# Two-layer conditioned transformer trunk: gated linear recurrence, windowed attention, feed-forward blocks

A Trainium2 kernel in raw Bass, and a series of changes to it. Each change is traced through the code, then its result is given.

The kernel keeps the activations `X` in SBUF and streams 204 weight tiles through three `WR` slots. The scalar engine rounds each tile to `WH`, the vector engine forms the remainder `WL`, and the tensor engine sums three float32r products per block into the PSUM slots. Layer 0 mixes tokens with a gated recurrence whose in-chunk scores are built level by level in `MA` and taken into `PS` under `masks`; layer 1 uses attention with rotary embedding and a sink column. After the first 16, modulation pieces arrive in four `AR` buffers between the weight tiles. Each engine runs its own program, and counted semaphores such as `w_in_done`, `w_hi_done`, `w_split`, `tile_done` and `scores_read` order them.

## The inputs

The reference program's inputs, by name, type and shape:

~~~text
x: float32 [1, 512, 1024]
c: float32 [1, 1024]
ctx: float32 [1, 256, 1024]
c_ctx: float32 [1024]
ada_w: float32 [2, 1024, 6144]
ada_b: float32 [2, 6144]
norm1_g: float32 [2, 1024]
norm2_g: float32 [2, 1024]
ffn_w_up: float32 [2, 1024, 5632]
ffn_conv_w: float32 [2, 3, 3, 2816]
ffn_conv_b: float32 [2, 2816]
ffn_w_down: float32 [2, 2816, 1024]
hg_w_in: float32 [1, 1024, 5120]
hg_lb_logits: float32 [3, 1024]
hg_norm_g: float32 [1, 128]
hg_w_out: float32 [1, 1024, 1024]
at_w_qkv: float32 [1, 1024, 1536]
at_b_qkv: float32 [1, 1536]
at_sink: float32 [1, 16]
at_w_out: float32 [1, 1024, 1024]
rt_w_in: float32 [0, 1024, 6144]
rt_decay_exp: float32 [0, 2, 4]
rt_w_out: float32 [0, 2048, 1024]
rw_mix: float32 [0, 6, 1024]
rw_w_rkv: float32 [0, 3, 1024, 1024]
rw_w0: float32 [0, 2, 1024]
rw_w1: float32 [0, 2, 1024, 64]
rw_w2: float32 [0, 2, 64, 1024]
rw_a0: float32 [0, 2, 1024]
rw_a1: float32 [0, 2, 1024, 64]
rw_a2: float32 [0, 2, 64, 1024]
rw_g1: float32 [0, 1024, 160]
rw_g2: float32 [0, 160, 1024]
rw_k_k: float32 [0, 1024]
rw_k_a: float32 [0, 1024]
rw_r_k: float32 [0, 16, 64]
rw_ln_w: float32 [0, 1024]
rw_ln_b: float32 [0, 1024]
rw_w_out: float32 [0, 1024, 1024]
final_norm_g: float32 [1024]
~~~

## The kernel

This version passes the check below. Parts that the changes do not touch are left out, as marked.

~~~python
from contextlib import ExitStack
import concourse.bass as bass
from concourse import mybir
F32 = mybir.dt.float32
F32R = mybir.dt.float32r
BF16 = mybir.dt.bfloat16
U8 = mybir.dt.uint8
ALU = mybir.AluOpType
ACT = mybir.ActivationFunctionType
AX = mybir.AxisListType
P = 128
D = 1024
KC = D // P
CTX, LAT = 256, 512
TOK = CTX + LAT
NCH = TOK // P
CCH = CTX // P
FF = 2816
FC = FF // P
GROUPS = (8, 8, 6)
HEADS = 8
GRID_H, GRID_W = LAT // 64, 64
EPS = 1e-6
LEVELS = 7
AT_SCALE = 64 ** -0.5
FWD = list(range(NCH))
BWD = list(range(CCH - 1, -1, -1)) + list(range(NCH - 1, CCH - 1, -1))
assert sum(GROUPS) == FC
PC0, PL0, PE0 = 512 - CTX, 512, 512 + LAT
HG0, HG1 = 128, 128 + TOK
HG_HALVES = [(slice(HG0, 512), slice(0, 384)), (slice(512, HG1), slice(384, TOK))]
T_HG, T_HGO = 0, 5 * HEADS
T_FF0 = T_HGO + KC
FF_TILES = 2 * FC + len(GROUPS) * KC
T_AT = T_FF0 + FF_TILES
T_ATO = T_AT + 12
T_FF1 = T_ATO + KC
TILES = T_FF1 + FF_TILES
ADA_GROUPS = 24
ADA_FIRST = 4
NB = 3
AHEAD = 2
SH1, SC1, G1, SH2, SC2, G2 = range(6)
SMALL = {}
_at = 0
for _n, _w in (("c", 2 * KC), ("ada_b", 96), ("n1", 16), ("n2", 16), ("conv", 10 * (2 * FC + 1)),
               ("lb", 24), ("hgn", 1), ("bqkv", 12), ("sink", 16), ("fin", 8)):
    SMALL[_n] = (_at, _at + _w)
    _at += _w
NSMALL = _at
class Tally:
    def __init__(self, base=0):
        self.n = base
    def add(self, n=1):
        self.n += n
        return self
    def now(self, back=0):
        return self.n - back
    def some(self, back=0):
        return self.n - back > 0
    def times(self, m, plus):
        return m * self.n + plus
    def half(self, back=0, unit=1):
        return unit * ((self.n - back + 1) // 2)
def trunk(nc, small_in, x_in, ada_in, w_in, ident_in, masks_in, rope_in, rot_in, tri_in, out):
    ctx = ExitStack()
    with ctx:
        def sb(name, shape, dt=F32, scope=ctx):
            return scope.enter_context(nc.sbuf_tensor(name, shape, dt))
        def sem(name):
            return ctx.enter_context(nc.semaphore(name))
        X = sb("X", [P, KC, TOK])
        with ExitStack() as s:
            PT = [[sb(f"PT{i}{b}", [P, 4, 4, P], F32, s) for b in range(2)] for i in range(2)]
            PT5 = [sb(f"PT5{i}", [P, 4, 2, P], F32, s) for i in range(2)]
            PB = [sb(f"PB{i}", [P, 5 * P + 1], F32, s) for i in range(3)]
        HH = sb("HH", [P, KC, TOK], F32R)
        HL = sb("HL", [P, KC, TOK], F32R)
        Y = sb("Y", [P, KC, TOK])
        with ExitStack() as s:
            WR = [sb(f"WR{i}", [P, KC, P], F32, s) for i in range(NB)]
        WL = [sb(f"WL{i}", [P, KC, P], F32R) for i in range(NB)]
        WH = [sb(f"WH{i}", [P, KC, P], F32R) for i in range(NB)]
        with ExitStack() as s:
            rope = sb("rope", [P, 2, LAT], F32, s)
            PB += [sb(f"PB{i}", [P, 5 * P + 1], F32, s) for i in range(3, 7)]
        AR = [sb(f"ada_raw{i}", [P, 2, 512]) for i in range(4)]
        ident = sb("ident", [P, P])
        ones = sb("ones", [P, 1])
        eps_t = sb("eps_t", [P, 1])
        sqrt_set = sb("sqrt_set", [P, 1])
        masks = sb("masks", [P, LEVELS + 1, P], U8)
        small = sb("small", [P, NSMALL])
        sig_c = sb("sig_c", [P, KC, 2])
        silu_w = sb("silu_w", [P, KC, 32])
        fold = sb("fold", [P, 2])
        ada = sb("ada", [P, 96, 2])
        coef = sb("coef", [P, KC, 2])
        lbt = sb("lbt", [P, 4, HEADS])
        oml = sb("oml", [P, HEADS])
        lbv = sb("lbv", [P, HEADS])
        std6 = sb("std6", [P, NCH])
        rstd6 = sb("rstd6", [P, NCH])
        cw = [sb(f"cw{i}", [P, 10]) for i in range(2)]
        def part(name):
            a, b = SMALL[name]
            return small[:, a:b]
# ... lines 108 to 117 left out
        with ExitStack() as s:
            FD = [sb(f"FD{i}", [P, 2, TOK], F32, s) for i in range(2)]
            KK = [sb(f"KK{i}", [P, 2, TOK], F32, s) for i in range(2)]
            QQ = [sb(f"QQ{i}", [P, 2, TOK], F32, s) for i in range(2)]
            Q = sb("Q", [P, TOK], F32, s)
            VT = sb("VT", [P, TOK], F32, s)
            V = sb("V", [P, TOK], F32, s)
            RF = sb("RF", [P, TOK], F32, s)
            RB = sb("RB", [P, TOK], F32, s)
            PS = sb("PS", [P, TOK], F32, s)
            SF = sb("SF", [P, NCH - 1, P], F32, s)
            SB = sb("SB", [P, NCH - 1, P], F32, s)
            KL = [sb(f"KL{i}", [P, TOK], F32, s) for i in range(2)]
        with ExitStack() as s:
            GH = sb("GH", [P, max(GROUPS), TOK], F32R, s)
            GL = sb("GL", [P, max(GROUPS), TOK], F32R, s)
            UW = (GRID_H + 2) * (GRID_W + 2)
            UP = [sb(f"UP{i}", [P, UW + CTX + 2], F32, s) for i in range(2)]
            ACC = [sb(f"ACC{i}", [P, TOK], F32, s) for i in range(2)]
            row2 = sb("row2", [P, 512], F32, s)
        with ExitStack() as s:
            KH = [sb(f"KH{i}", [P, TOK], F32R, s) for i in range(2)]
            KO = [sb(f"KO{i}", [P, TOK], F32R, s) for i in range(2)]
            QH = [sb(f"QH{i}", [P, 4, LAT], F32R, s) for i in range(2)]
            QO = [sb(f"QO{i}", [P, 4, LAT], F32R, s) for i in range(2)]
            AVT = sb("AVT", [P, TOK], F32, s)
            AV = [sb(f"AV{i}", [P, NCH, P], F32, s) for i in range(2)]
            KX = sb("KX", [P, CTX], F32, s)
            RAW = [sb(f"RAW{i}", [P, LAT], F32, s) for i in range(2)]
            ROT = sb("ROT", [P, LAT], F32, s)
# ... lines 148 to 155 left out
        SLOT = [ctx.enter_context(nc.psum_tensor(f"slot{i}", [P, 1024], F32)) for i in range(2)]
        MA = ctx.enter_context(nc.psum_tensor("MA", [P, 1024], F32))
        MB = ctx.enter_context(nc.psum_tensor("MB", [P, 1024], F32))
        LAT_SLOTS = [t[:, a:a + LAT] for t in (SLOT[0], SLOT[1], MA) for a in (0, 512)]
        NS = len(LAT_SLOTS)
        mask_stage = Y[:, 6:8, :].rearrange("p c t -> p (c t)")[:, 0:(LEVELS + 1) * P]
        SQ = [Y[:, 0, :], Y[:, 1, :]]
        SSQ = Y[:, 2, :]
        NT = [Y[:, 3, :], Y[:, 4, :]]
# ... lines 165 to 199 left out
        BACK, FORE = 0, 1
        def ada_row(n):
            return row0 if n < ADA_FIRST else RB if n < ADA_FIRST + HEADS else row2
        def of_level(t, at, tokens, s):
            whole = t[:, :, :]
            return bass.AP(whole.tensor, whole.offset + at, [list(whole.ap[0]), [2 * s, tokens // (2 * s)], [TOK + s, 2], [1, s]])
        def half(t, plane, s, which):
            return t[:, plane, :].rearrange("p (n two s) -> p n two s", two=2, s=s)[:, :, which, :]
        def total(t, plane, s, which):
            return half(t, plane, s, which)[:, :, 0:1]
        def spread_totals(t, plane, s, which):
            return total(t, plane, s, which).to_broadcast([P, TOK // (2 * s), s])
        def padded(u):
            return u[:, 0:UW].rearrange("p (h w) -> p h w", w=GRID_W + 2), u[:, UW:]
        def window(bi):
            first = max(bi - 1, 0)
            return first, min(bi + 1, LAT // P - 1) - first + 1
        UNITS = [(i, bi, r, half) for i in range(2) for bi in range(LAT // P) for r in range(4) for half in range(2)]
        PAIRS = len(UNITS) // 2
        BLOCKS = PAIRS // 4
        LEAD = 2
        NPB = len(PB)
        def chunks(u):
            return 2 + window(UNITS[u][1])[1]
        def fifths(u):
            return sum(1 for j in range(0, u, 4) if chunks(j) == 5)
        def spans(layer_tokens):
            lat = (slice(PL0, PE0), slice(CTX, TOK), 0)
            return [(slice(PC0, PL0), slice(0, CTX), 1), lat] if layer_tokens == TOK else [lat]
        def pieces_after():
            after, n, t = {}, 4 * ADA_FIRST, 5
# ... lines 231 to 245 left out
        PIECES = pieces_after()
        block = ctx.enter_context(nc.Block())
        @block.sync
        def _(sp):
            sp.dma_start(small[:, :], small_in).then_inc(small_in_done, 16)
            sp.dma_start(ident[:, :], ident_in).then_inc(ident_in_done, 16)
            sp.dma_start(X[:, :, :], x_in).then_inc(x_in_done, 16)
            for i in range(4):
                sp.dma_start(AR[i][:, :, :], ada_in[i].rearrange("p (f o) -> p f o", f=2)).then_inc(ada0_in[0], 16)
            for g in range(1, ADA_FIRST):
                sp.dma_start(AD0[:, 4 * g - 4:4 * g, :, :], ada_in[4 * g:4 * g + 4].rearrange("n p (f o) -> p n f o", f=2)).then_inc(ada0_in[g], 16)
            sp.dma_start(mask_stage, masks_in).then_inc(masks_in_done, 16)
            n = 4 * ADA_FIRST
            def load_piece(n):
                i = n - 4 * ADA_FIRST
                if i >= 4:
                    sp.wait_ge(pair_used, i // 2 - 1)
                sp.dma_start(AR[i % 4][:, :, :], ada_in[n].rearrange("p (f o) -> p f o", f=2)).then_inc(piece_in[i % 4], 16)
            for t in range(TILES):
                if t >= NB:
                    sp.wait_ge(tile_done, t - NB + 1)
                sp.dma_start(WR[t % NB][:, :, :], w_in[t]).then_inc(w_in_done[t % NB], 16)
                for _ in range(PIECES.get(t, 0)):
                    load_piece(n)
                    n += 1
                if t == T_AT + 2:
                    for s in range(2):
                        sp.wait_ge(evacuated[s], T_AT // 2)
                    sp.dma_start(rope[:, :, :], rope_in).then_inc(rope_done, 16)
                    sp.dma_start(rotm[:, :], rot_in).then_inc(rope_done, 16)
                    sp.dma_start(tri[:, :, :], tri_in).then_inc(rope_done, 16)
            for c in range(KC):
                sp.wait_ge(out_scaled, c + 1)
                sp.dma_start(out[:, c, :], Y[:, c, CTX:TOK]).then_inc(out_sent, 16)
            sp.wait_ge(out_sent, 16 * KC)
        @block.gpsimd
        def _(pool):
            def split_heads():
                pool.wait_ge(tile_done, T_HGO)
                for h in range(HEADS - 1):
                    pool.wait_ge(y_ready, h + 1)
                    pool.tensor_scalar(HH[:, h, :], Y[:, h, :], 1.0, 0.0, ALU.mult, ALU.add).then_inc(early_hi, 1)
                    pool.wait_ge(early_hi, h + 1)
                    pool.tensor_tensor(HL[:, h, :], Y[:, h, :], HH[:, h, :].bitcast(F32), ALU.subtract).then_inc(early_lo, 1)
# ... lines 290 to 302 left out
            def scaled_probs(u):
                n = chunks(u) * P
                pool.wait_ge(rden_ready, u + 1)
                pool.tensor_scalar(PB[u % NPB][:, 0:n], PB[u % NPB][:, 0:n], rden[u % 4][:, :], 1.0, ALU.mult, ALU.mult).then_inc(probs_scaled, 1)
# ... lines 307 to 309 left out
        def _(pe):
            mm = nc.tensor.matmul
            turn = nc.tensor.transpose
            tile, rows, pieces, stats, sums, parts = Tally(), Tally(), Tally(), Tally(), Tally(), Tally()
            def chunk(c):
                return slice(PC0 + c * P, PC0 + (c + 1) * P)
            def begin_tile(s):
                assert tile.now() % 2 == s
                tile.add()
                pe.wait_ge(w_split, tile.now())
                if tile.some(2):
                    pe.wait_ge(evacuated[s], tile.half(2))
            def products(s, half, k, hi, lo, kn=KC, hg=False):
                po, to = HG_HALVES[half] if hg else spans(TOK)[half][:2]
                w = tile.now(1) if (tile.now(1)) % 2 == s else tile.now(2)
                mm(SLOT[s][:, po], WH[w % NB][:, k, :], hi[:, k, to], start=(k == 0), stop=False)
                mm(SLOT[s][:, po], WH[w % NB][:, k, :], lo[:, k, to], start=False, stop=False)
                last = mm(SLOT[s][:, po], WL[w % NB][:, k, :], hi[:, k, to], start=False, stop=(k == kn - 1))
                if half == 1 and k == kn - 1:
                    last.then_inc(tile_done, 1)
            def both_halves(s, k, hi, lo, kn=KC):
                w = tile.now(1) if (tile.now(1)) % 2 == s else tile.now(2)
                for part, (wt, x) in enumerate(((WH, hi), (WH, lo), (WL, hi))):
                    for po, to, _ in spans(TOK):
                        last = mm(SLOT[s][:, po], wt[w % NB][:, k, :], x[:, k, to], start=(k == 0 and part == 0), stop=(k == kn - 1 and part == 2))
                if k == kn - 1:
                    last.then_inc(tile_done, 1)
            def half_tile(s, half, hi, lo, kn=KC, hg=False):
                for k in range(kn):
                    products(s, half, k, hi, lo, kn, hg)
# ... lines 340 to 349 left out
            def full_tile(s, tokens, hi, lo, kn=KC, hg=False):
                begin_tile(s)
                if tokens == TOK and not hg:
                    for k in range(kn):
                        both_halves(s, k, hi, lo, kn)
# ... lines 355 to 358 left out
            def third_tile(tokens, hg=False):
                begin_tile(0)
                for k in range(KC):
                    if tokens == TOK and not hg:
                        both_halves(0, k, HH, HL)
                    else:
                        for half in range(2) if tokens == TOK else (1,):
                            products(0, half, k, HH, HL, hg=hg)
            def more_tiles(pairs, tokens, hi, lo, kn=KC):
                for _ in range(pairs):
                    full_tile(0, tokens, hi, lo, kn)
                    full_tile(1, tokens, hi, lo, kn)
            def ada_turn():
                pe.wait_ge(ada_copied, rows.now())
                if rows.some(1):
                    pe.wait_ge(ada_ready, rows.now(1))
                for m in range(4):
                    last = mm(MB[:, 512 + 2 * m:514 + 2 * m], ada_row(rows.now(1))[:, m * P:(m + 1) * P], fold[:, :], start=True, stop=True)
                last.then_inc(ada_turned, 1)
            def ada_products(src, k):
                for f in range(4):
                    c = 2 * k + f
                    last = mm(MB[32 * f:32 * f + 32, 0:512], silu_w[:, c, :], src(f), start=(k == 0), stop=(k == 2))
                return last
            def ada_pair(k):
                i = pieces.now()
                pieces.add(2)
                for j in range(i, i + 2):
                    pe.wait_ge(piece_in[j % 4], 16 * (j // 4 + 1))
                ada_products(lambda f: AR[(i + f // 2) % 4][:, f % 2, :], k).then_inc(pair_used, 1)
                if k == 2:
                    rows.add()
            def ada_tiles(trips, tokens, hi, lo, kn=KC):
                for _ in range(trips):
                    for j in range(4):
                        begin_tile(j % 2)
                        for k in range(kn):
                            both_halves(j % 2, k, hi, lo, kn)
                            if j % 2 and k == 3:
                                ada_pair(j - 1)
                    ada_turn()
            def token_sums(src, first, dst=MA):
                stats.add()
                for c in range(first, NCH):
                    last = mm(dst[:, c:c + 1], src[:, c * P:(c + 1) * P], ones[:, :], start=True, stop=True)
                last.then_inc(ss_ready, 1)
            def spread(first):
                pe.wait_ge(rstd_ready, stats.now())
                for c in range(first, NCH):
                    last = mm(MB[:, chunk(c)], rstd6[:, c:c + 1].to_broadcast([P, P]), ident[:, :], start=True, stop=True)
                last.then_inc(rstd_spread, 1)
            def keep_busy(n):
                for _ in range(n):
                    mm(MA[:, 512:768], ident[:, :], small[:, 0:256], start=True, stop=True)
            def norm_pe(first, more=True):
                sums.add(KC - 1)
                if more:
                    keep_busy(6)
                pe.wait_ge(sq_added, sums.now())
                pe.wait_ge(ada_ready, rows.now())
                token_sums(SSQ, first)
                if more:
                    keep_busy(1)
                spread(first)
                if more:
                    keep_busy(7)
            pe.wait_ge(silu_ready, 1)
            for g in range(ADA_FIRST):
                pe.wait_ge(ada0_in[g], 16 if g else 64)
                for k in (0, 2):
                    if g == 0:
                        last = ada_products(lambda f: AR[k + f // 2][:, f % 2, :], k)
                    else:
                        last = ada_products(lambda f: AD0[:, 4 * g - 4 + k + f // 2, f % 2, :], k)
# ... lines 433 to 436 left out
                ada_turn()
                if g == ADA_FIRST - 2:
                    sums.add(KC - 1)
                    pe.wait_ge(sq_added, sums.now())
                    token_sums(SSQ, 0)
            pe.wait_ge(ada_ready, rows.now())
            spread(0)
            level, head, scored, mixed = Tally(), Tally(), Tally(), Tally()
            def level_scores(b, n):
                if n != 0:
                    level.add()
                    pe.wait_ge(level_ready, level.now())
                if n >= 0:
                    mixed.add()
                    pe.wait_ge(keys_mixed, mixed.now())
                if scored.some(0):
                    pe.wait_ge(scores_read, scored.now())
                scored.add()
                keys = KL[1] if n < 0 else KL[n % 2]
                w = P if scored.now() == 1 else 64
                for c in range(NCH):
                    for j in range(P // w):
                        i = 1 - j if n == LEVELS - 1 else j
                        at, to = c * P + i * w, c * P + j * w
                        if n < 0:
                            queries = Q[:, at:at + w]
                        elif n < LEVELS - 1:
                            queries = of_level(QQ[b], at, w, 2 ** n)
                        else:
                            queries = QQ[b][:, i, at:at + w]
                        last = mm(MA[j * w:(j + 1) * w, PC0 + at:PC0 + at + w], keys[:, to:to + w], queries, start=True, stop=True)
                last.then_inc(scores_done, 1)
            def value_turn(b):
                for c in range(NCH):
                    last = turn(MB[:, chunk(c)], VT[:, c * P:(c + 1) * P], ident[:, :])
                last.then_inc(v_turned, 1)
            def key_value(b):
                pe.wait_ge(kq_final, head.now())
                pe.wait_ge(ada_ready, rows.now())
                pe.wait_ge(v_ready, head.now())
                for plane, dst in ((0, MB), (1, MA)):
                    if dst is MA:
                        pe.wait_ge(scores_read, scored.now())
                    for c in range(NCH):
                        last = turn(dst[:, chunk(c)], KK[b][:, plane, c * P:(c + 1) * P], ident[:, :])
                    last.then_inc(k_turned, 1)
                for n, (kt, dst, order) in enumerate(((RF, MB, FWD), (RB, MA, BWD))):
                    pe.wait_ge(kt_ready, head.times(2, n - 1))
                    for c in order[:-1]:
                        t = slice(c * P, (c + 1) * P)
                        last = mm(dst[:, chunk(c)], kt[:, t], V[:, t], start=True, stop=True)
                    last.then_inc(kv_done, 1)
            def outputs(b):
                pe.wait_ge(states_ready, head.times(2, 0))
                for c in range(NCH):
                    t = slice(c * P, (c + 1) * P)
                    f, k = FWD.index(c), BWD.index(c)
                    last = mm(MB[:, chunk(c)], V[:, t], PS[:, t], start=True, stop=(f == 0 and k == 0))
                    if f > 0:
                        last = mm(MB[:, chunk(c)], SF[:, f - 1, :], QQ[b][:, FORE, t], start=False, stop=(k == 0))
                    if k > 0:
                        last = mm(MB[:, chunk(c)], SB[:, k - 1, :], QQ[b][:, BACK, t], start=False, stop=True)
                last.then_inc(o_done, 1)
            def head_sums():
                pe.wait_ge(o_squared, head.now())
                pe.wait_ge(o_evac, head.now())
                token_sums(RF, 0, MB)
            def head_spread():
                spread(0)
            def head_step(b, parity, tail=True, project=True):
                def between(n):
                    if tail and n == 0:
                        key_value(1 - b)
                    if tail and n == 1:
                        outputs(1 - b)
                    if n == 2:
# ... lines 513 to 532 left out
                for n in range(10):
                    if project:
                        s = (parity + n // 2) % 2
                        if n % 2 == 0:
                            begin_tile(s)
                        half_tile(s, n % 2, HH, HL, hg=True)
                    elif 2 <= n < HEADS + 1:
                        pe.wait_ge(early_lo, n - 1)
                        head_products(n - 2)
                    between(n)
            def head_products(k):
                for s in range(2):
                    for half in range(2):
                        products(s, half, k, HH, HL)
# ... lines 547 to 592 left out
            vals = Tally(HEADS)
            def value_turns(dst):
                for c in range(NCH):
                    last = turn(dst[:, chunk(c)], AVT[:, c * P:(c + 1) * P], ident[:, :])
                last.then_inc(v_turned, 1)
# ... lines 598 to 678 left out
            def lat_begin():
                tile.add()
                pe.wait_ge(w_split, tile.now())
                f = lat.now()
                lat.add()
                if f >= NS:
                    pe.wait_ge(slot_free[f % NS], f // NS)
                return f, tile.now(1)
            def lat_products(opened, k, kn, hi, lo):
                f, w = opened
                dst, t = LAT_SLOTS[f % NS], slice(CTX, TOK)
                mm(dst, WH[w % NB][:, k, :], hi[:, k, t], start=(k == 0), stop=False)
                mm(dst, WH[w % NB][:, k, :], lo[:, k, t], start=False, stop=False)
                last = mm(dst, WL[w % NB][:, k, :], hi[:, k, t], start=False, stop=(k == kn - 1))
                if k == kn - 1:
                    last.then_inc(tile_done, 1)
# ... lines 695 to 727 left out
        def _(act):
# ... lines 729 to 732 left out
            def split_high(last):
                while high.now() <= min(last, TILES - 1):
                    t = high.now()
                    act.wait_ge(w_in_done[t % NB], 16 * (t // NB + 1))
                    go(WH[t % NB][:, :, :], WR[t % NB][:, :, :], ACT.Copy).then_inc(w_hi_done, 1)
                    high.add()
            def next_tile():
                split_high(tile.now() + AHEAD)
                tile.add()
                act.wait_ge(tile_done, tile.now())
# ... lines 743 to 746 left out
            def skip_tiles(n):
                split_high(tile.now() + n - 1 + AHEAD)
                tile.add(n)
            def token_std(scale, first, src=MA):
                stats.add()
                act.wait_ge(ss_ready, stats.now())
                go(std6[:, first:NCH], src[:, first:NCH], ACT.Sqrt, bias=eps_t[:, :], scale=scale).then_inc(std_ready, 1)
            def square(c, t):
                if c >= 2:
                    act.wait_ge(sq_added, added.now() + max(1, c - 2))
                go(SQ[c % 2][:, t], X[:, c, t], ACT.Square).then_inc(sq_ready, 1)
            def norm_act(tokens, shift, tiles=None, early=False, ring=None):
                t = slice(TOK - tokens, TOK)
                for c in range(KC if tiles is not None else 0):
# ... lines 761 to 784 left out
            def ada_copy():
                rows.add()
                act.wait_ge(pair_used, rows.times(2, -2 * ADA_FIRST))
                go(ada_row(rows.now(1))[:, 0:512], MB[:, 0:512], ACT.Copy).then_inc(ada_copied, 1)
            rows = Tally(ADA_FIRST)
            def mixer_hi(tokens, first=0):
                t = slice(TOK - tokens, TOK)
                for c in range(first, KC):
                    go(HH[:, c, t], Y[:, c, t], ACT.Copy).then_inc(hi_ready, 1)
            head = Tally()
            def decays(b, plane, s):
                next_tile()
                go(FD[b][:, plane, :], SLOT[s][:, HG0:HG1], ACT.Sigmoid)
                go(KK[b][:, 1 - plane, :], SLOT[s][:, HG0:HG1], ACT.Sigmoid, scale=-1.0).then_inc(evacuated[s], 1)
            def query(s, h):
                next_tile()
                go(Q[:, :], SLOT[s][:, HG0:HG1], ACT.Copy, scale=oml[:, h:h + 1]).then_inc(evacuated[s], 1)
            mixes, scores = Tally(), Tally()
            def mix_keys(b, n):
# ... lines 804 to 807 left out
                if n or scores.some():
                    act.wait_ge(scores_done, scores.times(LEVELS + 1, n))
                for plane in range(2):
                    k = KL[n % 2][:, :].rearrange("p (n two s) -> p n two s", two=2, s=s)[:, :, plane, :]
                    last = go(k, half(KK[b], plane, s, plane), ACT.Copy)
                last.then_inc(keys_mixed, 1)
            def values(s):
                next_tile()
                go(VT[:, :], SLOT[s][:, HG0:HG1], ACT.Copy).then_inc(evacuated[s], 1)
            def gate(s, h):
                next_tile()
                go(Y[:, h, :], SLOT[s][:, HG0:HG1], ACT.Sigmoid).then_inc(gate_sig, 1)
            def value_copy(b):
                act.wait_ge(v_turned, head.now())
                go(V[:, :], MB[:, PC0:PE0], ACT.Copy).then_inc(v_ready, 1)
            def key_copies():
                for n, (dst, src) in enumerate(((RF, MB), (RB, MA))):
                    act.wait_ge(k_turned, head.times(2, n - 1))
                    go(dst[:, :], src[:, PC0:PE0], ACT.Copy).then_inc(kt_ready, 1)
            def output_copies():
                act.wait_ge(o_done, head.now())
                go(RF[:, :], MB[:, PC0:PE0], ACT.Square).then_inc(o_squared, 1)
                go(V[:, :], MB[:, PC0:PE0], ACT.Copy, scale=hgn).then_inc(o_evac, 1)
            def head_step(b, parity, h, tail=True, project=True):
                s = parity
                mix_keys(b, 0)
# ... lines 834 to 866 left out
            for g in range(ADA_FIRST):
                act.wait_ge(ada0_used, g + 1)
                go(ada_row(g)[:, :], MB[:, 0:512], ACT.Copy).then_inc(ada_copied, 1)
                if g == ADA_FIRST - 2:
                    token_std(1.0 / D, 0)
# ... lines 872 to 939 left out
                def gate_chunk(i, b, back):
                    f = lat.now(1 + 2 * back)
                    act.wait_ge(conv_done, conv_n.now(back))
                    go(ACC[b][:, CTX:TOK], ACC[b][:, CTX:TOK], ACT.Gelu).then_inc(gelu_done, 1)
                    act.wait_ge(slot_free[f % NS], f // NS + 1)
                    go(GH[:, i, CTX:TOK], ACC[b][:, CTX:TOK], ACT.Copy).then_inc(g_hi, 1)
# ... lines 946 to 962 left out
            def raw(s, j):
                if j % 6 > 0:
                    next_tile()
                n = j - j // 6
                if n >= 2:
                    act.wait_ge(roped, n - 1)
                go(RAW[n % 2][:, :], SLOT[s][:, PL0:PE0], ACT.Identity, bias=bqkv[:, j:j + 1]).then_inc(evacuated[s], 1)
            def rounded(i, j):
                act.wait_ge(rope_sum, 5 * i + j + 1)
                dst = KH[i][:, CTX:TOK] if j == 0 else QH[i][:, j - 1, :]
                go(dst, RAW[(5 * i + j) % 2][:, :], ACT.Copy).then_inc(rope_hi, 1)
            def value_copy_at(i, src):
                vals.add()
                act.wait_ge(v_turned, vals.now())
                go(AV[i][:, :, :], src[:, PC0:PE0].rearrange("p (c f) -> p c f", f=P), ACT.Copy).then_inc(v_ready, 1)
            def projected(i):
                next_tile()
# ... lines 980 to 988 left out
                next_tile()
                go(AVT[:, :], SLOT[1][:, PC0:PE0], ACT.Identity, bias=bqkv[:, i * 6 + 5:i * 6 + 6]).then_inc(evacuated[1], 1)
                rounded(i, 4)
            def at_exp(u):
                n = chunks(u) * P + 1
                act.wait_ge(row_max, u + 1)
                act.wait_ge(sink_col, u + 1)
                go(PB[u % NPB][:, 0:n], PB[u % NPB][:, 0:n], ACT.Exp, scale=-1.0, bias=nmax[u % 4][:, :], accum_out=den[u % 4][:, :]).then_inc(probs_ready, 1)
# ... lines 997 to 1026 left out
        def _(dve):
# ... lines 1028 to 1030 left out
            low = Tally()
            def split_low(last):
                while low.now() <= min(last, TILES - 1):
                    t = low.now()
                    dve.wait_ge(w_hi_done, t + 1)
                    tt(WL[t % NB][:, :, :], WR[t % NB][:, :, :], WH[t % NB][:, :, :].bitcast(F32), ALU.subtract).then_inc(w_split, 1)
                    low.add()
            def mark(ins):
                steps.add()
                ins.then_inc(dve_step, 1)
            def settle():
                dve.wait_ge(dve_step, steps.now())
            def link(ins):
                mark(ins)
                settle()
# ... lines 1046 to 1064 left out
            def ada_add(j):
                dve.wait_ge(ada_turned, rows.now())
                tt(ada[:, j:j + 4, :], MB[:, 512:520].rearrange("p (m v) -> p m v", v=2),
                   ada_b[:, j:j + 4].unsqueeze(2).to_broadcast([P, 4, 2]), ALU.add).then_inc(ada_ready, 1)
            def add_square(c, tokens):
                t = slice(TOK - tokens, TOK)
                if c == 0:
                    return
# ... lines 1073 to 1076 left out
                tt(SSQ[:, t], SQ[0][:, t] if c == 1 else SSQ[:, t], SQ[c % 2][:, t], ALU.add).then_inc(sq_added, 1)
            def token_rstd(first):
                stats.add()
                dve.wait_ge(std_ready, stats.now())
                nc.vector.reciprocal(rstd6[:, first:NCH], std6[:, first:NCH]).then_inc(rstd_ready, 1)
            dve.wait_ge(ident_in_done, 16)
            link(tt(fold[:, :], ident[:, 0:2], ident[:, 32:34], ALU.add))
            link(tt(fold[:, :], fold[:, :], ident[:, 64:66], ALU.add))
            tt(fold[:, :], fold[:, :], ident[:, 96:98], ALU.add).then_inc(fold_ready, 1)
            for c in range(KC):
                add_square(c, TOK)
# ... lines 1088 to 1092 left out
            def norm_dve(tokens, gain, scale, shift, early=False):
                t = slice(TOK - tokens, TOK)
                squares.add(KC)
                if scale is not None:
                    dve.wait_ge(ada_ready, rows.now())
                    link(stt(coef[:, :, :], ada[:, scale:scale + KC, :], 1.0, gain.unsqueeze(2).to_broadcast([P, KC, 2]), ALU.add, ALU.mult))
                if not early:
                    token_rstd((TOK - tokens) // P)
                dve.wait_ge(rstd_spread, stats.now())
                if scale is None:
                    for c in range(KC):
                        stt(Y[:, c, t], X[:, c, t], gain[:, c:c + 1], MB[:, PL0:PE0], ALU.mult, ALU.mult).then_inc(out_scaled, 1)
                    return
                lows = his.now()
                def scaled(c):
                    if c >= 2:
                        dve.wait_ge(lo_ready, lows + c - 1)
                    for po, to, v in spans(tokens):
                        last = stt(NT[c % 2][:, to], X[:, c, to], coef[:, c, v:v + 1], MB[:, po], ALU.mult, ALU.mult)
                    last.then_inc(normed, 1)
                def low(c):
                    his.add()
                    dve.wait_ge(hi_ready, his.now())
                    for _, to, v in spans(tokens):
                        last = stt(HL[:, c, to], NT[c % 2][:, to], ada[:, shift + c, v:v + 1], HH[:, c, to].bitcast(F32), ALU.add, ALU.subtract)
                    last.then_inc(lo_ready, 1)
                scaled(0)
                if early:
                    split_low(tile.now() + AHEAD)
                for c in range(KC):
                    if c + 1 < KC:
                        scaled(c + 1)
                    low(c)
                    if c == 5 and not early:
                        split_low(tile.now() + AHEAD)
            def mixer_lo(tokens, first=0):
                t = slice(TOK - tokens, TOK)
                for c in range(first, KC):
                    his.add()
                    dve.wait_ge(hi_ready, his.now())
                    tt(HL[:, c, t], Y[:, c, t], HH[:, c, t].bitcast(F32), ALU.subtract).then_inc(lo_ready, 1)
            def residual(tokens, gate):
                for c in range(KC):
                    split_low(tile.now() + AHEAD)
                    tile.add()
                    dve.wait_ge(tile_done, tile.now())
                    for po, to, v in spans(tokens):
                        last = stt(X[:, c, to], SLOT[c % 2][:, po], ada[:, gate + c, v:v + 1], X[:, c, to], ALU.mult, ALU.add)
                    last.then_inc(evacuated[c % 2], 1)
            def last_residual(tokens, gate):
                for c in range(KC):
                    split_low(tile.now() + AHEAD)
                    tile.add()
                    dve.wait_ge(tile_done, tile.now())
                    for po, to, v in spans(tokens):
                        last = stt(X[:, c, to], SLOT[c % 2][:, po], ada[:, gate + c, v:v + 1], X[:, c, to], ALU.mult, ALU.add)
                    last.then_inc(evacuated[c % 2], 1)
                    if c > 0:
# ... lines 1151 to 1161 left out
            def decayed_queries(b):
                mark(tt(QQ[b][:, :, :], Q[:, :].unsqueeze(1).to_broadcast([P, 2, TOK]), FD[b][:, :, :], ALU.mult))
            def diagonal(b):
                level.add()
                tt(KL[1][:, :], KK[b][:, 0, :], KK[b][:, 1, :], ALU.add).then_inc(level_ready, 1)
            def merge_keys(b, n):
                s = 2 ** n
# ... lines 1169 to 1176 left out
            def merge_queries(b, n, done):
                s = 2 ** n
                dve.wait_ge(scores_done, done)
                q, f = QQ[b], FD[b]
                tt(half(q, FORE, s, 1), half(q, FORE, s, 1), spread_totals(f, FORE, s, 0), ALU.mult)
                last = tt(half(q, BACK, s, 0), half(q, BACK, s, 0), spread_totals(f, BACK, s, 1), ALU.mult)
                if n < LEVELS - 1:
                    level.add()
                    last.then_inc(level_ready, 1)
                else:
                    last.then_inc(kq_final, 1)
            def merge_totals(b, n):
                if n < LEVELS - 1:
                    dve.wait_ge(level_ready, level.now())
                else:
                    dve.wait_ge(kq_final, head.now())
                s = 2 ** n
                for plane in (FORE, BACK):
                    mark(tt(total(FD[b], plane, s, 0), total(FD[b], plane, s, 0), total(FD[b], plane, s, 1), ALU.mult))
            taken = Tally()
            def take(n):
# ... lines 1198 to 1201 left out
                for c in range(2):
                    t = slice(c * TOK // 2, (c + 1) * TOK // 2)
                    last = nc.vector.copy_predicated(
                        PS[:, t].rearrange("p (c t) -> p c t", t=P), masks[:, n:n + 1, :].to_broadcast([P, NCH // 2, P]),
# ... lines 1206 to 1220 left out
            def head_out(h):
                dve.wait_ge(rstd_spread, stats.now())
                link(tt(V[:, :], V[:, :], MB[:, PC0:PE0], ALU.mult))
                y = Y[:, h:h + 1, :].rearrange("p o t -> p (o t)")
                tt(y, y, V[:, :], ALU.mult).then_inc(y_ready, 1)
            def gate(s, h):
                dve.wait_ge(gate_sig, gates.add().now())
                y = Y[:, h:h + 1, :].rearrange("p o t -> p (o t)")
                tt(y, y, SLOT[s][:, HG0:HG1], ALU.mult).then_inc(evacuated[s], 1)
            gates = Tally()
            def head_step(b, parity, h, j0, tail=True, project=True):
                forget(b, parity, h)
                first = tile.now()
# ... lines 1234 to 1332 left out
                def gate_mult(b, back):
                    f = lat.now(1 + 2 * back)
                    dve.wait_ge(gelu_done, conv_n.now(back))
                    dve.wait_ge(tile_done, tile.now(2 * back))
                    tt(ACC[b][:, CTX:TOK], ACC[b][:, CTX:TOK], LAT_SLOTS[f % NS], ALU.mult).then_inc(slot_free[f % NS], 1)
                def gate_low(i, b, back):
                    dve.wait_ge(g_hi, conv_n.now(back))
                    tt(GL[:, i, CTX:TOK], ACC[b][:, CTX:TOK], GH[:, i, CTX:TOK].bitcast(F32), ALU.subtract).then_inc(g_lo, 1)
# ... lines 1341 to 1400 left out
            SWAP = [(p + 16) % 32 for p in range(32)]
# ... lines 1402 to 1410 left out
            def rope_low(n):
                i, j = n // 5, n % 5
                hi, lo = (KH[i][:, CTX:TOK], KO[i][:, CTX:TOK]) if j == 0 else (QH[i][:, j - 1, :], QO[i][:, j - 1, :])
                dve.wait_ge(rope_hi, n + 1)
                tt(lo, RAW[n % 2][:, :], hi.bitcast(F32), ALU.subtract).then_inc(roped, 1)
# ... lines 1416 to 1428 left out
            def edges(bi):
                at = 5 if bi == 0 else 0
                return edge[:, at * P:(at + 2 + window(bi)[1]) * P]
# ... lines 1432 to 1441 left out
            def inverse_sum(u):
                dve.wait_ge(probs_ready, u + 1)
                if u >= 4:
                    dve.wait_ge(probs_scaled, u - 3)
                nc.vector.reciprocal(rden[u % 4][:, :], den[u % 4][:, :]).then_inc(rden_ready, 1)
            def at_evac(v):
                i, bi, _, _ = UNITS[8 * v]
                dve.wait_ge(pv_done, v + 1)
                cp(Y[:, i * 4:i * 4 + 4, CTX + bi * P:CTX + (bi + 1) * P], SLOT[1][:, 512:1024].rearrange("p (r q) -> p r q", q=P)).then_inc(at_out, 1)
# ... lines 1451 to 1471 left out
def kernel(**inputs):
# ... lines 1473 to 1478 left out
    def cols(v):
        return np.ascontiguousarray(v.reshape(-1, P).T)
    def tiles(w):
        k, n = w.shape
        if k < D:
            w = np.concatenate([w, np.zeros((D - k, n), w.dtype)])
        return w.reshape(KC, P, n // P, P).transpose(2, 1, 0, 3)
# ... lines 1486 to 1534 left out
    rope = np.stack([np.tile(np.cos(ang).T, (2, 1)), np.tile(np.sin(ang).T, (2, 1))], axis=1).astype(f)
# ... lines 1536 to 1549 left out
    aps = [nc.dram_tensor(f"in_{n}", v.shape, mybir.dt.from_np(v.dtype), kind="ExternalInput").ap() for n, v in arrays.items()]
    out = nc.dram_tensor("out", (P, KC, LAT), F32, kind="ExternalOutput").ap()
# ... lines 1552 to 1556 left out
~~~

## The check

Each version is built for the chip and then run in the instruction-level simulator with its race detector on. The run must end, and the outputs must be finite and agree with the reference within bounds. A version can fail by a data race (a PSUM bank conflict among them), a semaphore race, a deadlock, NaN or inf, wrong values, a read of memory that it has not written, or a refusal by the build. The simulator fills memory that was never written with NaN and refuses most reads of bytes that still belong to an earlier tile.

## Change 1, to the kernel above

~~~diff
--- before.py
+++ after.py
@@ -453,18 +453,18 @@
                     pe.wait_ge(scores_read, scored.now())
                 scored.add()
                 keys = KL[1] if n < 0 else KL[n % 2]
-                w = P if scored.now() == 1 else 64
+                w = 64 if n == 6 else 32
                 for c in range(NCH):
                     for j in range(P // w):
-                        i = 1 - j if n == LEVELS - 1 else j
-                        at, to = c * P + i * w, c * P + j * w
+                        i = j ^ 1 if n >= 5 else j
+                        at = c * P + i * w
                         if n < 0:
                             queries = Q[:, at:at + w]
-                        elif n < LEVELS - 1:
+                        elif n < 5:
                             queries = of_level(QQ[b], at, w, 2 ** n)
                         else:
-                            queries = QQ[b][:, i, at:at + w]
-                        last = mm(MA[j * w:(j + 1) * w, PC0 + at:PC0 + at + w], keys[:, to:to + w], queries, start=True, stop=True)
+                            queries = QQ[b][:, i % 2, at:at + w]
+                        last = mm(MA[j * w:(j + 1) * w, PC0 + at:PC0 + at + w], keys[:, c * P + j * w:c * P + (j + 1) * w], queries, start=True, stop=True)
                 last.then_inc(scores_done, 1)
             def value_turn(b):
                 for c in range(NCH):
~~~

The change computes every score level in 32-wide blocks, or 64-wide ones at `n == 6`, drops the full-width first call, and moves `n == 5` to paired blocks read from `QQ` by plane. Two things are to be checked: whether the planes and columns picked at `n == 5` equal those `of_level` gave, and whether every element of `MA` that `take` reads has been written by then.

For `n == 5` the span `s` is 32, and `of_level` walks groups of 64 columns: 32 from plane 0, then a step of `TOK + s` to the next 32 columns in plane 1. Query block `i` therefore came from plane `i % 2` at column `c * P + 32 * i`, which is what `QQ[b][:, i % 2, at:at + w]` names. Planes and columns agree.

At the first score call `i` equals `j`, so each chunk receives four 32 x 32 blocks, 4096 of its 16384 elements. Rows 0–31 of chunk 0 receive columns 256–287 of `MA`, and columns 288–383 stay empty: `token_sums` writes columns 0–5 and `keep_busy` columns 512–767. The second call stands behind `pe.wait_ge(scores_read, scored.now())` with count 1, so its blocks cannot come first. The `copy_predicated` in `take` spans `[P, NCH // 2, P]`, every row and column of three chunks, and reads the empty elements. Whatever the predicate then discards, that read breaks the simulator's rule on unwritten memory.

Verdict: it reads memory that it has not written, or goes out of bounds.

Result: the version read memory that it had not written, or went out of bounds.

~~~text
RuntimeError: Attempt to read data for psum tensor MA (id: 3) accessed memory that's partially uninitialized
~~~

## Change 2, to the kernel above

~~~diff
--- before.py
+++ after.py
@@ -38,6 +38,7 @@
 TILES = T_FF1 + FF_TILES
 ADA_GROUPS = 24
 ADA_FIRST = 4
+ADA_ORDER = (0, 2, 1, 3)
 NB = 3
 AHEAD = 2
 SH1, SC1, G1, SH2, SC2, G2 = range(6)
@@ -84,7 +85,8 @@
         with ExitStack() as s:
             rope = sb("rope", [P, 2, LAT], F32, s)
             PB += [sb(f"PB{i}", [P, 5 * P + 1], F32, s) for i in range(3, 7)]
-        AR = [sb(f"ada_raw{i}", [P, 2, 512]) for i in range(4)]
+        AR0 = sb("ada_raw", [P, 4, 2, 512])
+        AR = [AR0[:, i, :, :] for i in range(4)]
         ident = sb("ident", [P, P])
         ones = sb("ones", [P, 1])
         eps_t = sb("eps_t", [P, 1])
@@ -452,19 +454,12 @@
                 if scored.some(0):
                     pe.wait_ge(scores_read, scored.now())
                 scored.add()
-                keys = KL[1] if n < 0 else KL[n % 2]
-                w = P if scored.now() == 1 else 64
                 for c in range(NCH):
-                    for j in range(P // w):
-                        i = 1 - j if n == LEVELS - 1 else j
-                        at, to = c * P + i * w, c * P + j * w
-                        if n < 0:
-                            queries = Q[:, at:at + w]
-                        elif n < LEVELS - 1:
-                            queries = of_level(QQ[b], at, w, 2 ** n)
-                        else:
-                            queries = QQ[b][:, i, at:at + w]
-                        last = mm(MA[j * w:(j + 1) * w, PC0 + at:PC0 + at + w], keys[:, to:to + w], queries, start=True, stop=True)
+                    t = slice(c * P, (c + 1) * P)
+                    if n < 0:
+                        last = mm(MA[:, chunk(c)], KL[1][:, t], Q[:, t], start=True, stop=True)
+                    else:
+                        last = mm(MA[:, chunk(c)], KL[n % 2][:, t], of_level(QQ[b], c * P, P, 2 ** n), start=True, stop=True)
                 last.then_inc(scores_done, 1)
             def value_turn(b):
                 for c in range(NCH):
@@ -1117,13 +1112,11 @@
                         last = stt(HL[:, c, to], NT[c % 2][:, to], ada[:, shift + c, v:v + 1], HH[:, c, to].bitcast(F32), ALU.add, ALU.subtract)
                     last.then_inc(lo_ready, 1)
                 scaled(0)
-                if early:
-                    split_low(tile.now() + AHEAD)
                 for c in range(KC):
                     if c + 1 < KC:
                         scaled(c + 1)
                     low(c)
-                    if c == 5 and not early:
+                    if c == 5:
                         split_low(tile.now() + AHEAD)
             def mixer_lo(tokens, first=0):
                 t = slice(TOK - tokens, TOK)
~~~

The change makes the `AR` buffers views of one tensor, adds `ADA_ORDER`, issues full-width score matmuls, and moves the early `split_low` to `c == 5`. Two things are to be checked: whether the full blocks in `MA` hold the right score wherever `take` selects, and whether nothing that `norm_dve` waits for up to `low(5)` depends on the `w_split` increments issued after it.

Each score is one column of `KL` times one query column. Below `n == 6`, `of_level` over 128 tokens yields the same columns as over two runs of 64. At `n == 6`, `s` is 64, so columns 0–63 come from plane 0 and 64–127 from plane 1, as in `QQ[b][:, i, at:at + w]`. The old blocks keep their values, the rest of each chunk is now written too, and no chunk crosses column 512. The wait on `scores_read` stays in front.

The printed waits on `w_split` are the tensor engine's, in `begin_tile` and `lat_begin`; `spread(0)`, which raises `rstd_spread`, precedes the first tile. `tile_done` reaches 1 after products that read `HH` through k = 7, so the scalar engine's `hi_ready` increments for those chunks precede the end of tile 0. Nothing up to `low(5)` needs `w_split`. The awaited `w_hi_done` counts come in the kernel above with `normed` at 1; here `normed` is at 7. The `AR` views cover the same four 4096-byte ranges per partition.

Verdict: it passes the check.

Result: the version passed the check.

## Change 3, on top of change 2

~~~diff
--- before.py
+++ after.py
@@ -38,7 +38,6 @@
 TILES = T_FF1 + FF_TILES
 ADA_GROUPS = 24
 ADA_FIRST = 4
-ADA_ORDER = (0, 2, 1, 3)
 NB = 3
 AHEAD = 2
 SH1, SC1, G1, SH2, SC2, G2 = range(6)
@@ -85,8 +84,7 @@
         with ExitStack() as s:
             rope = sb("rope", [P, 2, LAT], F32, s)
             PB += [sb(f"PB{i}", [P, 5 * P + 1], F32, s) for i in range(3, 7)]
-        AR0 = sb("ada_raw", [P, 4, 2, 512])
-        AR = [AR0[:, i, :, :] for i in range(4)]
+        AR = [sb(f"ada_raw{i}", [P, 2, 512]) for i in range(4)]
         ident = sb("ident", [P, P])
         ones = sb("ones", [P, 1])
         eps_t = sb("eps_t", [P, 1])
@@ -1112,11 +1110,13 @@
                         last = stt(HL[:, c, to], NT[c % 2][:, to], ada[:, shift + c, v:v + 1], HH[:, c, to].bitcast(F32), ALU.add, ALU.subtract)
                     last.then_inc(lo_ready, 1)
                 scaled(0)
+                if early:
+                    split_low(tile.now() + AHEAD)
                 for c in range(KC):
                     if c + 1 < KC:
                         scaled(c + 1)
                     low(c)
-                    if c == 5:
+                    if c == 5 and not early:
                         split_low(tile.now() + AHEAD)
             def mixer_lo(tokens, first=0):
                 t = slice(TOK - tokens, TOK)
~~~

The change removes `ADA_ORDER`, allocates the `AR` buffers as four tensors again, and puts the early `split_low` back right after `scaled(0)`, keeping the full-width score matmuls. Two things are to be checked: whether the `w_hi_done` counts awaited there can arrive with only `scaled(0)` issued, and whether the four `AR` tensors keep a layout safe beside `rope` and the later `PB` buffers.

The early `split_low` waits for `w_hi_done` at `t + 1`, counts 1 to 3 with `AHEAD` = 2. `split_high` makes each increment after one wait, on `w_in_done[t % NB]`, and the sync engine issues loads 0, 1 and 2 unconditionally, because `t >= NB` starts at 3. The copy into `WH` reads `WR` only, so it needs no `NT` or `HL`. The kernel above, which passes, holds the vector engine at this same line with `normed` at 1. The scalar engine's lines are in neither diff, and the wider score matmuls read `Q`, or `QQ`, which `decayed_queries` forms from `Q`; `query` fills `Q` after a `tile_done` wait. The counts arrive.

`AR` is allocated after the scope of `rope` and the later `PB` buffers closes, so it reuses their bytes. Four tensors of 2 x 512 floats take 4 x 4096 = 16384 bytes per partition, exactly the span of `AR0`. `rope` takes 4096 bytes and the four `PB` buffers 10256, all inside that span. Each overlap is between the same bytes under the same waits, so the layout is safe.

Verdict: it passes the check.

Result: the version passed the check.

## Change 4, on top of change 2

~~~diff
--- before.py
+++ after.py
@@ -1112,11 +1112,13 @@
                         last = stt(HL[:, c, to], NT[c % 2][:, to], ada[:, shift + c, v:v + 1], HH[:, c, to].bitcast(F32), ALU.add, ALU.subtract)
                     last.then_inc(lo_ready, 1)
                 scaled(0)
+                if early:
+                    split_low(tile.now() + AHEAD)
                 for c in range(KC):
                     if c + 1 < KC:
                         scaled(c + 1)
                     low(c)
-                    if c == 5:
+                    if c == 5 and not early:
                         split_low(tile.now() + AHEAD)
             def mixer_lo(tokens, first=0):
                 t = slice(TOK - tokens, TOK)
~~~

The change moves the early call of `split_low` in `norm_dve` from after `low(5)` to right after `scaled(0)`, leaving the non-early call at `c == 5`. Two things are to be checked: whether each `WL` buffer rewritten there has had its last matmul read, and whether the scalar engine can reach the awaited `w_hi_done` counts without a `normed` or `lo_ready` increment that follows the call.

`low` starts at 0 and `AHEAD` is 2, so the early call writes `WL[0]`, `WL[1]` and `WL[2]` for tiles 0 to 2; no matmul has read these slots earlier. For any later tile the sync engine waits `sp.wait_ge(tile_done, t - NB + 1)`, which means tile t - 3, the previous user of the slot, is done. The load then raises `w_in_done`, `split_high` raises `w_hi_done`, and only then does `split_low` write. Each buffer is free when it is rewritten.

The call waits for `w_hi_done` at 1, 2 and 3. `split_high` has a single wait, on `w_in_done`, and the first three loads are issued unconditionally because `t >= NB` begins at 3. Its copy reads `WR`, not `NT`. The scalar engine's lines are untouched, and the kernel above, which passes, stops the vector engine at this line with `normed` at 1 and `lo_ready` still to come. What else differs, the `AR` views of equal size and the score matmuls that follow tile 0, puts nothing before these increments. The counts are reached.

Verdict: it passes the check.

Result: the version passed the check.
